# A change to a kernel

A Trainium2 kernel in raw Bass. Each change is traced through the code before it is run; then its result is given, and at the end why.

## The inputs

From the reference program:

~~~python
D_MODEL = 2048
BATCH = 1
SEQ = 256
DEPTH = 1
CHUNK = 64
EPS = 1e-6
M_HEADS = 8
M_HEAD_DIM = D_MODEL // M_HEADS
M_WIDTH = M_HEADS * M_HEAD_DIM
M_CONV = 4
A_HEADS = 8
A_QK_DIM = D_MODEL // (2 * A_HEADS * 2) * 2
A_V_DIM = 2 * A_QK_DIM
A_QK_WIDTH = A_HEADS * 2 * A_QK_DIM
A_WIDTH = A_HEADS * A_V_DIM
Q_BLOCK = 128
ALIBI_SLOPES = 2.0 ** (-8.0 * np.arange(1, A_HEADS + 1) / A_HEADS)
D_FF = 5632
FF_CONV = 3
IN_SIZES = (2 * M_WIDTH,
            M_WIDTH,
            M_WIDTH,
            2 * M_HEADS,
            A_QK_WIDTH,
            A_QK_WIDTH,
            A_WIDTH,
            2 * D_MODEL)
IN_TOTAL = int(sum(IN_SIZES))
IN_SPLITS = [int(s) for s in np.cumsum(IN_SIZES)[:-1]]
kernel_name = 'hybrid_mlstm_diffattn_convffn'
_drawn_inputs = setup_inputs
def setup_inputs(seed: int = 0) -> dict:
    key = jax.random.key(seed)
    ks = jax.random.split(key, 24)
    f32 = jnp.float32
    def nrm(k, shape, scale):
        return jax.random.normal(k, shape, f32) * scale
    def gain(k, n):
        return 1.0 + nrm(k, (DEPTH, n), 0.02)
    b_i = nrm(ks[3], (DEPTH, M_HEADS), 0.1)
    b_f = jnp.linspace(3.0, 6.0, M_HEADS, dtype=f32)[None, :] + nrm(ks[4], (DEPTH, M_HEADS), 0.1)
    return {
        'x': nrm(ks[0], (BATCH, SEQ, D_MODEL), 1.0),
        'g_pre_mix': gain(ks[1], D_MODEL),
        'w_in': nrm(ks[2], (DEPTH, D_MODEL, IN_TOTAL), D_MODEL ** -0.5),
        'b_gates': jnp.concatenate([b_i, b_f], axis=-1),
        'm_conv_w': nrm(ks[5], (DEPTH, M_CONV, 2 * M_WIDTH), M_CONV ** -0.5),
        'm_conv_b': nrm(ks[6], (DEPTH, 2 * M_WIDTH), 0.02),
        'm_head_norm': gain(ks[7], M_WIDTH),
        'lambda_q1': nrm(ks[8], (DEPTH, A_QK_DIM), 0.1),
        'lambda_k1': nrm(ks[9], (DEPTH, A_QK_DIM), 0.1),
        'lambda_q2': nrm(ks[10], (DEPTH, A_QK_DIM), 0.1),
        'lambda_k2': nrm(ks[11], (DEPTH, A_QK_DIM), 0.1),
        'a_head_norm': gain(ks[12], A_WIDTH),
        'w_branch_m': nrm(ks[13], (DEPTH, M_WIDTH, D_MODEL), M_WIDTH ** -0.5),
        'w_branch_a': nrm(ks[14], (DEPTH, A_WIDTH, D_MODEL), A_WIDTH ** -0.5),
        'w_out': nrm(ks[15], (DEPTH, D_MODEL, D_MODEL), D_MODEL ** -0.5),
        'g_post_mix': gain(ks[16], D_MODEL),
        'g_pre_ffn': gain(ks[17], D_MODEL),
        'w_up': nrm(ks[18], (DEPTH, D_MODEL, 2 * D_FF), D_MODEL ** -0.5),
        'ffn_conv_w': nrm(ks[19], (DEPTH, FF_CONV, 2 * D_FF), FF_CONV ** -0.5),
        'ffn_conv_b': nrm(ks[20], (DEPTH, 2 * D_FF), 0.02),
        'w_down': nrm(ks[21], (DEPTH, D_FF, D_MODEL), D_FF ** -0.5),
        'g_post_ffn': gain(ks[22], D_MODEL),
    }
def setup_inputs(seed=0):
    import zlib
    import numpy as np
    out = dict(_drawn_inputs(seed))
    spreads = {}
    factors = {'m_conv_b': 8.0,
     'm_head_norm': 6.09,
     'a_head_norm': 4.23,
     'g_post_mix': 3.504,
     'g_pre_ffn': 3.415,
     'ffn_conv_b': 3.428,
     'g_post_ffn': 4.887}
    for name, (base, spread) in spreads.items():
        noise = np.random.default_rng([zlib.crc32(name.encode()), seed]).standard_normal(out[name].shape)
        drawn = base * np.exp(spread * noise) if base else spread * noise
        out[name] = __import__('jax').numpy.asarray(drawn.astype(out[name].dtype))
    for name, factor in factors.items():
        out[name] = (out[name] * factor).astype(out[name].dtype)
    return out
~~~

## The kernel

This version passes the check below. Parts that the changes do not touch are left out, as marked.

~~~python
from contextlib import ExitStack
import numpy as np
import concourse.bass as bass
from concourse import mybir
F32 = mybir.dt.float32
F32R = mybir.dt.float32r
ALU = mybir.AluOpType
ACT = mybir.ActivationFunctionType
AX_X = mybir.AxisListType.X
ds = bass.ds
P = 128
T = 256
TB = T // P
D = 2048
KT = D // P
# ... lines 16 to 63 left out
HALF = D // 2
# ... lines 65 to 93 left out
def build_layer(nc, x, w_in, w_branch_m, w_branch_a, w_out, g_post_mix, w_up, w_down, g_post_ffn,
# ... lines 95 to 106 left out
    ctx = ExitStack()
    with ctx:
        def sb(name, shape, dt=F32, stack=ctx):
            return stack.enter_context(nc.sbuf_tensor(name, shape, dt))
        def sem(name):
            return ctx.enter_context(nc.semaphore(name))
        raw = sb("raw", [P, RING, UNIT])
        w_hi = sb("w_hi", [P, RING * PITCH], F32R)
        w_lo = sb("w_lo", [P, RING * PITCH], F32R)
        sb("h_shift", [P, 16])
        h = sb("h", [P, 2 * KT * T + 16], F32R)
        h_hi, h_lo = (h[:, i * KT * T:(i + 1) * KT * T].rearrange("p (k t) -> p k t", t=T) for i in range(2))
        chan = sb("chan", [P, C_ALL])
        shp = sb("shp", [P, S_ALL])
        stat = sb("stat", [P, 16])
        terms = sb("terms", [P, 3, 4])
        ident = shp[:, S_ID:S_ID + P]
        mix = ExitStack()
        gm = sb("gm", [P, KT, T], stack=mix)
        hm_hi = sb("hm_hi", [P, KT, T], F32R, stack=mix)
        hm_lo = sb("hm_lo", [P, KT, T], F32R, stack=mix)
        ha_hi = sb("ha_hi", [P, KT, T], F32R, stack=mix)
        ha_lo = sb("ha_lo", [P, KT, T], F32R, stack=mix)
        heads = ExitStack()
        qT = sb("qT", [P, 4, T], stack=heads)
        kT = sb("kT", [P, 4, T], stack=heads)
        v_hi = sb("v_hi", [P, TB, 2, V_PITCH], F32R, stack=heads)
        sb("v_shift", [P, 16], stack=heads)
        v_lo = sb("v_lo", [P, TB, 2, V_PITCH], F32R, stack=heads)
        og = sb("og", [P, 4, T], stack=heads)
        neg_g = sb("neg_g", [P, HEADS, T], stack=heads)
        prob = sb("prob", [P, 4, 384], stack=heads)
        at_hi = sb("at_hi", [P, AT_ALL], F32R, stack=heads)
# ... lines 140 to 145 stand in the diff
        ss = sb("ss", [P, 16], stack=heads)
        mx = sb("mx", [P, 2, 2, 2], stack=heads)
        sm = sb("sm", [P, 2, 2, 2], stack=heads)
        den2 = sb("den2", [P, 2, 2], stack=heads)
        floor2 = sb("floor2", [P, 2, 2], stack=heads)
        heads.close()
        branch = ExitStack()
        y = sb("y", [P, KT, T], stack=branch)
        ga = sb("ga", [P, 4, T], stack=branch)
        y_tmp = sb("y_tmp", [P, 4, T], stack=branch)
        sb("ks_shift", [P, 16], stack=branch)
        ks_hi = sb("ks_hi", [P, RING, T], F32R, stack=branch)
        ks_lo = sb("ks_lo", [P, RING, T], F32R, stack=branch)
        branch.close()
        mix.close()
        x1 = sb("x1", [P, TB, D])
        act = sb("act", [P, FT, T])
        gpost = sb("gpost", [P, 1, D])
        sb("gap", [P, 5 * KT * T - TB * D - FT * T - D])
        xn = sb("xn", [P, TB, D])
        gate = xn[:, 0, :].rearrange("p (t c) -> p t c", c=T)
        poly = xn[:, 1, :].rearrange("p (t c) -> p t c", c=T)
        ps = ctx.enter_context(nc.psum_tensor("ps", [P, 8, 512], F32))
        raw_loaded = [sem(f"raw_loaded{i}") for i in range(RING)]
        first_loaded = sem("first_loaded")
        raw_free = sem("raw_free")
        hi_done = sem("hi_done")
        lo_done = raw_free
        pe_done = sem("pe_done")
        x_loaded = [sem(f"x_loaded{i}") for i in range(len(ROW_PIECES))]
        ident_loaded = sem("ident_loaded")
        chan_loaded = sem("chan_loaded")
        tables_loaded = sem("tables_loaded")
        wif_loaded = sem("wif_loaded")
        lam_loaded = sem("lam_loaded")
        chan_ready = sem("chan_ready")
        x_ms = sem("x_ms")
        x_sum = sem("x_sum")
        x_rs = sem("x_rs")
        xn_ready = [sem(f"xn_ready{b}") for b in range(TB)]
        h_psum = sem("h_psum")
        h_hi_done = sem("h_hi_done")
        first_hi = sem("first_hi")
        first_lo = sem("first_lo")
        h_done = sem("h_done")
        wif_h = sem("wif_h")
        wif_ready = sem("wif_ready")
        gates_psum = sem("gates_psum")
        gates_lo = sem("gates_lo")
        gates_sb = sem("gates_sb")
        gates_log = sem("gates_log")
        wif_zero = sem("wif_zero")
        pool_step = sem("pool_step")
        gate_io2 = sem("gate_io2")
        gates_ready = sem("gates_ready")
        lam_dots = sem("lam_dots")
        lam_exp = sem("lam_exp")
        lam_ready = sem("lam_ready")
        read_act = sem("read_act")
        read_dve = sem("read_dve")
        conv_bias = sem("conv_bias")
# ... lines 207 to 212 stand in the diff
        a_exp = sem("a_exp")
        a_prob = sem("a_prob")
        a_probT = sem("a_probT")
        a_probT_sb = sem("a_probT_sb")
        a_at_lo = sem("a_at_lo")
        a_num = sem("a_num")
        a_ss = sem("a_ss")
        a_rs = sem("a_rs")
        a_on = sem("a_on")
        a_onT = sem("a_onT")
        a_hi = sem("a_hi")
        a_done = sem("a_done")
        m_arg = sem("m_arg")
        m_w = sem("m_w")
        m_score = sem("m_score")
        m_at = sem("m_at")
        m_at_hi = sem("m_at_hi")
        m_at_lo = sem("m_at_lo")
        m_num = sem("m_num")
        m_ss = sem("m_ss")
        m_d2 = sem("m_d2")
        m_rs = sem("m_rs")
        m_on = sem("m_on")
        m_onT = sem("m_onT")
        m_gated = sem("m_gated")
        m_hi = sem("m_hi")
        m_done = sem("m_done")
        ga_read = sem("ga_read")
        bm_read = sem("bm_read")
        ba_read = sem("ba_read")
        y_ready = sem("y_ready")
        ks_h = sem("ks_h")
# ... lines 245 to 312 left out
        def _(sp):
# ... lines 314 to 317 left out
            def chunk_unit(u, view, col):
                k = 2 * (u % UNITS_CHUNK)
                return raw[:, u % RING, :].rearrange("p (k c) -> p k c", k=2), view[:, k:k + 2, ds(col, 512)]
            def rows_loads(turns, per_turn, base, view):
# ... lines 322 to 325 left out
                with sp.Fori(1, turns - 1) as turn:
                    for u in range(per_turn):
                        k, half = rows_place(u, False)
                        load(turn * per_turn + (base + u), u % RING,
                             (raw[:, u % RING:u % RING + 1, :],
                              view[:, ds(turn * 4 + k, 1), half * UNIT:(half + 1) * UNIT]))
# ... lines 332 to 367 left out
        def _(pool):
# ... lines 369 to 384 left out
            nc.gpsimd.memset(hm_hi[:, :, 0:P].bitcast(F32), 0.0).then_inc(wif_zero, 1)
# ... lines 386 to 398 left out
            then(nc.gpsimd.tensor_tensor(a0[:, PADS:], a0[:, PADS:], gate_log, ALU.subtract))
# ... lines 400 to 404 left out
            then(nc.gpsimd.tensor_tensor(iT, iT, F, ALU.subtract))
            then(nc.gpsimd.tensor_scalar(g0[:, PADS:], iT, 0.0, None, ALU.max))
            src, dst = g0, g1
            for k in (1, 2, 4, 8, 16, 32, 64, 128):
                then(nc.gpsimd.tensor_tensor(rise, src[:, PADS - k:384 - k], src[:, PADS:], ALU.subtract))
# ... lines 410 to 442 left out
        def _(scalar):
            def copy(out_ap, in_ap, scale=1.0):
                return nc.scalar.activation(out_ap, in_ap, ACT.Copy, scale=scale)
            def split(n4, n, slot, at):
                scalar.wait_ge(raw_loaded[slot], n4 * 16 + 16)
                scalar.wait_ge(pe_done, n + 1)
                copy(w_hi[:, at:at + UNIT], raw[:, slot, :]).then_inc(hi_done, 1)
# ... lines 450 to 452 left out
            def banks(lo, n, k):
                return ps[:, lo:lo + n, :].rearrange("p b (t c) -> p (b t) c", c=k)
            def norm_tiles(count, gain, between):
                for k in range(KT):
# ... lines 457 to 460 left out
                    ins = copy(h_hi[:, k, :], ps[:, tile_bank(k), k % 2 * T:k % 2 * T + T],
# ... lines 462 to 464 left out
            def split_first(c, done):
# ... lines 466 to 468 left out
                copy(w_hi[:, at:at + 512], raw[:, 0, c:c + 512]).then_inc(done, 1)
# ... lines 470 to 473 left out
            nc.scalar.sem_inc(read_act, 2)
# ... lines 475 to 477 left out
            for i in range(len(ROW_PIECES)):
                scalar.wait_ge(x_loaded[i], 16)
                squares(row_piece(gm_rows, i), i, ROW_PIECES[i], ha_hi[:].rearrange("p t c -> p (t c)"), X_MS, x_ms)
            scalar.wait_ge(wif_loaded, 16)
            scalar.wait_ge(wif_zero, 1)
            copy(hm_hi[:, :, 0:HEADS], wif_raw[:, :, 0:HEADS])
            copy(hm_hi[:, :, F_ROW:F_ROW + HEADS], wif_raw[:, :, HEADS:]).then_inc(wif_h, 1)
# ... lines 485 to 492 left out
            lams = on[:].rearrange("p a b c -> p (a b c)")
            scalar.dma_start(lams[:, 0:4 * QKD], lambdas.partition_broadcast(P)).then_inc(lam_loaded, 16)
            def gate_rows():
                scalar.wait_ge(gates_psum, 1)
                for part, row in ((iT, LO_ROW), (f_lo, LO_ROW + F_ROW)):
                    ins = nc.scalar.activation(part, ps[row:row + HEADS, 7, 0:T], ACT.Identity,
                                               bias=chan[row:row + HEADS, C_GB:C_GB + 1])
                ins.then_inc(gates_lo, 1)
            def gate_exponents():
                scalar.wait_ge(gates_sb, 1)
                nc.scalar.activation(gate_log, fT, ACT.Abs)
                scalar.drain()
                nc.scalar.activation(gate_log, gate_log, ACT.Exp, scale=-1.0)
                scalar.wait_ge(lam_dots, 1)
                nc.scalar.activation(lam[:, 0:2], lam[:, 0:2], ACT.Exp).then_inc(lam_exp, 1)
                scalar.drain()
                nc.scalar.activation(gate_log, gate_log, ACT.Ln, bias=1.0).then_inc(gates_log, 1)
                scalar.wait_ge(chan_loaded, 32)
                scalar.wait_ge(chan_ready, 1)
            def conv_terms(g, c, pair, dst, tiles):
                for t in tiles:
                    tile = g * 4 + (t + (KT if c == 4 else 0))
                    nc_in = ps[:, 2 * pair + t // 2, t % 2 * T:t % 2 * T + T]
                    ins = nc.scalar.activation(dst[:, t, :], nc_in, ACT.Identity, bias=chan[:, ds(tile + C_MCB, 1)],
                                               scale=chan[:, ds(tile + (C_MCW + 96), 1)])
                ins.then_inc(conv_bias, 1)
            def mix_turn(g, first):
                for u in range(U_MIX):
                    if u or not first:
                        split_ahead(g, U_MIX, BASE_MIX, u, home_mix)
                    if first and u == 3:
                        gate_rows()
                    if first and u == 5:
# ... lines 526 to 535 stand in the diff
                    if u in (20, 22):
                        j = (u - 20) // 2
                        scalar.wait_ge(a_max, g * 2 + (j + 1))
                        for m in range(2):
                            for blk, (c0, c1) in enumerate(((0, 128), (128, 384))):
                                ins = nc.scalar.activation(prob[:, 2 * j + m, c0:c1], prob[:, 2 * j + m, c0:c1], ACT.Exp,
                                                           bias=mx[:, j, blk, m:m + 1], scale=SCALE_A,
                                                           accum_out=sm[:, j, blk, m:m + 1])
                        ins.then_inc(a_exp, 1)
                    if u == 25:
                        scalar.wait_ge(a_probT, g + 1)
                        copy(two_blocks(at_hi), ps[:, 4:6, 0:2 * P])
                        copy(last_block(at_hi), ps[:, 4:6, 2 * P:3 * P]).then_inc(a_probT_sb, 1)
                    if u == 28:
                        scalar.wait_ge(a_num, g + 1)
                        for j in range(2):
                            for b in range(TB):
# ... lines 553 to 558 stand in the diff
                            ins = nc.scalar.activation(ha_hi[:, ds(g * 4 + t, 1), :],
                                                       ps[:, 4 + t // 2:5 + t // 2, t % 2 * T:t % 2 * T + T], ACT.Copy,
                                                       scale=chan[:, ds(g * 4 + (C_GAH + t), 1)])
                        ins.then_inc(a_hi, 1)
                    if u in (31, 32, 39, 40):
                        c = 3 if u < 35 else 4
                        dst = qT if c == 3 else kT
                        t0 = 0 if u % 8 == 7 else 2
                        if t0 == 0:
                            scalar.wait_ge(pe_done, g * U_MIX + units_done(u))
                        conv_terms(g, c, c % 2, dst, (t0, t0 + 1))
                    if u in (34, 43):
                        dst = qT if u == 34 else kT
                        scalar.wait_ge(conv_sum, g * 4 + (2 if u == 34 else 4))
                        nc.scalar.activation(prob[:].rearrange("p a b -> p (a b)")[:, 0:4 * T],
                                             dst[:].rearrange("p t c -> p (t c)"), ACT.Tanh, scale=0.5).then_inc(conv_tanh, 1)
                    if u == 45:
                        scalar.wait_ge(m_arg, g + 1)
                        for j in range(2):
                            for b, (c0, c1) in enumerate(((0, 256), (256, 384))):
                                ins = nc.scalar.activation(prob[:, j, c0:c1], prob[:, j, c0:c1], ACT.Exp,
                                                           bias=um[:, 0, b, ds(g * 2 + j, 1)])
                        ins.then_inc(m_w, 1)
                    if u == 47:
                        scalar.wait_ge(pe_done, g * U_MIX + units_done(u))
                        copy(v_hi[:, :, :, 0:HD], ps[:, 2:4, :].rearrange("p b (j c) -> p b j c", j=2)).then_inc(read_act, 1)
                    if u == 48:
                        scalar.wait_ge(m_at, g + 1)
                        copy(two_blocks(at_hi), prob[:, 2:4, 0:2 * P])
                        copy(last_block(at_hi), prob[:, 2:4, 2 * P:3 * P]).then_inc(m_at_hi, 1)
                    if u == 52:
                        scalar.wait_ge(m_num, g + 1)
# ... lines 591 to 595 left out
                        nc.scalar.activation(floor2[:], um[:, 1, :, ds(g * 2, 2)].rearrange("p b j -> p j b"), ACT.Exp,
                                             scale=-2.0).then_inc(m_ss, 1)
                    if u == 55:
                        scalar.wait_ge(pe_done, g * U_MIX + units_done(u))
                        nc.scalar.activation(og[:], banks(0, 2, T), ACT.Tanh, scale=0.5).then_inc(read_act, 1)
                    if u == 59:
                        scalar.wait_ge(m_gated, g + 2)
                        tmp = prob[:].rearrange("p a b -> p (a b)")[:, 0:4 * T].rearrange("p (t c) -> p t c", c=T)
                        for t in range(4):
                            ins = nc.scalar.activation(hm_hi[:, ds(g * 4 + t, 1), :], tmp[:, t:t + 1, :], ACT.Copy,
                                                       scale=chan[:, ds(g * 4 + (C_GMH + t), 1)])
                        ins.then_inc(m_hi, 1)
                    if u == 63:
                        scalar.wait_ge(pe_done, g * U_MIX + units_done(u))
                        nc.scalar.activation(gm[:, ds(g * 4, 4), :], banks(2, 2, T), ACT.Tanh, scale=0.5).then_inc(read_act, 1)
# ... lines 611 to 613 left out
            def first_tiles(src, scale, ready):
                scalar.wait_ge(*ready)
                for k in range(RING):
                    copy(ks_hi[:, k:k + 1, :], src[:, k:k + 1, :], scale=scale).then_inc(ks_h, 1)
            def branch_turn(g, last):
                for u in range(U_BR):
                    split_ahead(g, U_BR, BASE_BR, u, away)
                    if u == 7:
                        scalar.wait_ge(pe_done, g * U_BR + units_done(BASE_BR + u))
                        scalar.wait_ge(y_ready, g + 1)
                        nc.scalar.activation(ga[:], banks(4, 2, T), ACT.Tanh, scale=0.5).then_inc(ga_read, 1)
# ... lines 625 to 629 left out
            def split_last(first_unit, u):
# ... lines 631 to 634 left out
                copy(last_split(u)[0], raw[:, u % RING, :]).then_inc(hi_done, 1)
            def rows_phase(turns, per_turn, base, src, scale, src_ready, then_load, rest=None):
                if rest:
                    rest()
                def turn(g, first, last):
                    for u in range(per_turn):
# ... lines 641 to 648 left out
                        if k:
                            copy(ks_hi[:, k % RING:k % RING + 1, :], src[:, ds(g * 4 + k, 1), :], scale=scale).then_inc(ks_h, 1)
# ... lines 651 to 669 left out
            def first_up_split(u):
                scalar.wait_ge(raw_loaded[u], BASE_UP // RING * 16 + 16)
                copy(w_hi[:, away(u):away(u) + UNIT], raw[:, u, :]).then_inc(hi_done, 1)
# ... lines 673 to 685 left out
            def up_terms(g, first_tile, pair, dst):
                for t in range(4):
                    tile = g * 4 + (first_tile + t)
                    ins = nc.scalar.activation(dst[:, t, :], ps[:, 2 * pair + t // 2, t % 2 * T:t % 2 * T + T], ACT.Identity,
                                               bias=chan[:, ds(tile + C_FCB, 1)], scale=chan[:, ds(tile + (C_FCW + 176), 1)])
# ... lines 691 to 725 left out
        def _(vec):
            def stt(out_ap, in0, scalar, in1, op0, op1):
                return nc.vector.scalar_tensor_tensor(out=out_ap, in0=in0, scalar=scalar, in1=in1, op0=op0, op1=op1)
            def split(n, slot, at):
                vec.wait_ge(hi_done, n + 1)
                nc.vector.tensor_tensor(w_lo[:, at:at + UNIT], raw[:, slot, :],
                                        w_hi[:, at:at + UNIT].bitcast(F32), ALU.subtract).then_inc(lo_done, 1)
# ... lines 733 to 735 left out
            def norm_tiles(count, gain, between):
                for k in range(KT):
# ... lines 738 to 741 left out
                    stt(h_lo[:, k, :], ps[:, tile_bank(k), k % 2 * T:k % 2 * T + T], chan[:, gain + k:gain + k + 1],
                        h_hi[:, k, :].bitcast(F32), ALU.mult, ALU.subtract).then_inc(h_done, 1)
# ... lines 744 to 776 left out
            def split_first(c, hi, lo):
                at = away(0) + c
                vec.wait_ge(hi, 1)
                nc.vector.tensor_tensor(w_lo[:, at:at + 512], raw[:, 0, c:c + 512], w_hi[:, at:at + 512].bitcast(F32),
                                        ALU.subtract).then_inc(lo, 1)
# ... lines 782 to 788 left out
                normed(1, gm_rows, gm_rows, 0, (Q2,))
            def split_two():
                split(2, 2, away(2))
                normed(0, gm_rows, gm_rows, 0, (Q3,))
                normed(1, gm_rows, gm_rows, 0, (Q3,))
            def wif_parts():
                vec.wait_ge(wif_h, 1)
                for col, c0 in ((0, 0), (F_ROW, HEADS)):
                    ins = nc.vector.tensor_tensor(hm_hi[:, :, LO_ROW + col:LO_ROW + col + HEADS], wif_raw[:, :, c0:c0 + HEADS],
                                                  hm_hi[:, :, col:col + HEADS].bitcast(F32), ALU.subtract)
                ins.then_inc(wif_ready, 1)
            split_first(0, first_hi, first_lo)
            normed(1, gm_rows, gm_rows, 0, (Q0_REST,))
            norm_tiles(0, C_GPM, {2: split_second_half, 4: split_one, 6: split_two, 12: lambda: split(3, 3, away(3))})
            def gate_sums():
                vec.wait_ge(gates_lo, 1)
                nc.vector.tensor_tensor(iT, ps[0:HEADS, 7, 0:T], iT, ALU.add)
                nc.vector.tensor_tensor(fT, ps[F_ROW:F_ROW + HEADS, 7, 0:T], f_lo, ALU.add).then_inc(gates_sb, 1)
            lams = on[:].rearrange("p a b c -> p (a b c)")
            def lambda_dots():
                nc.vector.tensor_scalar(chan[:, C_GMH:C_GMH + KT], chan[:, C_GMH:C_GMH + KT], 0.5, None, ALU.mult)
                nc.vector.tensor_scalar(chan[:, C_GAH:C_GAH + KT], chan[:, C_GAH:C_GAH + KT], 1.0 - LAM_INIT, None,
                                        ALU.mult).then_inc(chan_ready, 1)
                vec.wait_ge(lam_loaded, 16)
                nc.vector.tensor_tensor(lams[:, 512:768], lams[:, 0:256], lams[:, 256:512], ALU.mult)
                vec.drain()
                nc.vector.reduce_sum(lam[:, 0:2], lams[:, 512:768].rearrange("p (a c) -> p a c", a=2), AX_X).then_inc(lam_dots, 1)
            def lambda_full():
                vec.wait_ge(lam_exp, 1)
                stt(lam[:, 2:3], lam[:, 1:2], -LAM_INIT, lam[:, 0:1], ALU.add, ALU.subtract)
                vec.wait_ge(chan_loaded, 32)
                vec.wait_ge(tables_loaded, 16)
# ... lines 821 to 826 stand in the diff
                        tile = g * 4 + (first_tile + t)
                        off = t % 2 * T
                        ins = stt(dst[:, t, j:], ps[:, 2 * pair + t // 2, off:off + T - j],
                                  chan[:, ds(tile + (weight + (taps - 1 - j) * stride), 1)], dst[:, t, j:], ALU.mult, ALU.add)
                    if j < taps - 1:
                        vec.drain()
                return ins
            def mix_turn(g, first):
                for u in range(U_MIX):
                    if u or not first:
                        split_ahead(g, U_MIX, BASE_MIX, u, home_mix)
                    if first and u == 3:
                        gate_sums()
                    if first and u == 4:
# ... lines 841 to 846 stand in the diff
                        stt(prob[:, 2 * j:2 * j + 2, :], alibi, shp[:, ds(g * 2 + (S_SLOPE + j), 1)],
                            ps[:, 4 + 2 * j:6 + 2 * j, 0:384], ALU.mult, ALU.add)
                        vec.drain()
                        nc.vector.reduce_max(mx[:, j, 0, :], prob[:, 2 * j:2 * j + 2, 0:128], AX_X)
                        nc.vector.reduce_max(mx[:, j, 1, :], prob[:, 2 * j:2 * j + 2, 128:384], AX_X)
                        vec.drain()
                        nc.vector.tensor_scalar(mx[:, j, :, :], mx[:, j, :, :], -SCALE_A, None, ALU.mult).then_inc(a_max, 1)
                    if u in (21, 23):
                        j = (u - 21) // 2
                        vec.wait_ge(a_exp, g * 2 + (j + 1))
                        nc.vector.reciprocal(sm[:, j, :, :], sm[:, j, :, :])
                        vec.drain()
                        nc.vector.tensor_scalar(sm[:, j, :, 1:2], sm[:, j, :, 1:2], lam[:, 2:3], None, ALU.mult)
                        for blk, (c0, c1) in enumerate(((0, 128), (128, 384))):
                            nc.vector.tensor_scalar(prob[:, 2 * j, c0:c1], prob[:, 2 * j, c0:c1], sm[:, j, blk, 0:1], None, ALU.mult)
                        vec.drain()
                        for blk, (c0, c1) in enumerate(((0, 128), (128, 384))):
                            ins = stt(prob[:, 2 * j, c0:c1], prob[:, 2 * j + 1, c0:c1], sm[:, j, blk, 1:2],
                                      prob[:, 2 * j, c0:c1], ALU.mult, ALU.add)
                        ins.then_inc(a_prob, 1)
                    if u in (24, 48):
                        vec.wait_ge(read_act, g * 6 + (5 if u == 24 else 6))
                        rows = ps[:, 0:2, :] if u == 24 else ps[:, 2:4, :]
                        nc.vector.tensor_tensor(v_lo[:, :, :, 0:HD], rows.rearrange("p b (j c) -> p b j c", j=2),
                                                v_hi[:, :, :, 0:HD].bitcast(F32), ALU.subtract).then_inc(v_lo_done, 1)
                    if u == 26:
                        vec.wait_ge(a_probT_sb, g + 1)
                        nc.vector.tensor_tensor(two_blocks(at_lo), ps[:, 4:6, 0:2 * P], two_blocks(at_hi).bitcast(F32), ALU.subtract)
                        nc.vector.tensor_tensor(last_block(at_lo), ps[:, 4:6, 2 * P:3 * P], last_block(at_hi).bitcast(F32),
                                                ALU.subtract).then_inc(a_at_lo, 1)
                    if u == 49:
                        vec.wait_ge(m_at_hi, g + 1)
                        nc.vector.tensor_tensor(two_blocks(at_lo), prob[:, 2:4, 0:2 * P], two_blocks(at_hi).bitcast(F32), ALU.subtract)
                        nc.vector.tensor_tensor(last_block(at_lo), prob[:, 2:4, 2 * P:3 * P], last_block(at_hi).bitcast(F32),
                                                ALU.subtract).then_inc(m_at_lo, 1)
# ... lines 882 to 888 left out
                    if u == 38:
                        vec.wait_ge(a_hi, g + 1)
                        for t in range(4):
                            ins = stt(ha_lo[:, ds(g * 4 + t, 1), :], ps[:, 4 + t // 2:5 + t // 2, t % 2 * T:t % 2 * T + T],
                                      chan[:, ds(g * 4 + (C_GAH + t), 1)], ha_hi[:, ds(g * 4 + t, 1), :].bitcast(F32),
                                      ALU.mult, ALU.subtract)
                        ins.then_inc(a_done, 1)
                    if u in (31, 33, 39, 41):
# ... lines 897 to 899 left out
                        ins = conv_taps(g, c, c % 2, qT if c == 3 else kT, (t0, t0 + 1), 4, (c - 3) * KT, C_MCW, 32)
# ... lines 901 to 903 left out
                    if u in (35, 44):
                        dst = (qT if u == 35 else kT)[:].rearrange("p t c -> p (t c)")
                        vec.wait_ge(conv_tanh, g * 2 + (1 if u == 35 else 2))
                        stt(dst, flat[:, 0:4 * T], 1.0, dst, ALU.add, ALU.mult).then_inc(qk_ready, 1)
                    if u == 44:
                        vec.drain()
                        vec.wait_ge(gates_ready, 80)
                        for j in range(2):
                            row = neg_g[:, ds(g * 2 + j, 1), :]
# ... lines 913 to 933 left out
                    if u == 59:
                        vec.wait_ge(m_onT, g + 1)
                        vec.wait_ge(read_act, g * 6 + 7)
                        stt(flat[:, 0:4 * T].rearrange("p (a b) -> p a b", a=2), og[:].rearrange("p (a t) c -> p a (t c)", a=2),
                            1.0, ps[:, 4:6, :], ALU.add, ALU.mult).then_inc(m_gated, 1)
                    if u == 60:
                        vec.wait_ge(m_hi, g + 1)
                        tmp = flat[:, 0:4 * T].rearrange("p (t c) -> p t c", c=T)
                        for t in range(4):
                            ins = stt(hm_lo[:, ds(g * 4 + t, 1), :], tmp[:, t:t + 1, :], chan[:, ds(g * 4 + (C_GMH + t), 1)],
                                      hm_hi[:, ds(g * 4 + t, 1), :].bitcast(F32), ALU.mult, ALU.subtract)
# ... lines 945 to 950 left out
            def branch_sum(g):
# ... lines 952 to 955 left out
                nc.vector.tensor_tensor(y[:, ds(g * 4, 4), :], y[:, ds(g * 4, 4), :], y_tmp[:], ALU.add).then_inc(y_ready, 1)
            def tile_rest(src, scale, k, slot, count):
                vec.wait_ge(ks_h, count)
                stt(ks_lo[:, slot:slot + 1, :], src[:, k, :], scale, ks_hi[:, slot:slot + 1, :].bitcast(F32),
                    ALU.mult, ALU.subtract).then_inc(ks_done, 1)
# ... lines 961 to 963 left out
            def branch_turn(g, last):
                for u in range(U_BR):
# ... lines 966 to 968 left out
                    if u == 15:
                        vec.wait_ge(pe_done, g * U_BR + units_done(BASE_BR + u))
                        vec.wait_ge(read_act, 6 * TURNS_MIX + 2)
                        stt(halves(y[:, ds(g * 4, 4), :]), halves(gm[:, ds(g * 4, 4), :]), 1.0, ps[:, 0:2, :],
# ... lines 973 to 978 left out
            def split_last(first_unit, u):
                vec.wait_ge(hi_done, first_unit + u + 1)
                hi, lo = last_split(u)
                nc.vector.tensor_tensor(lo, raw[:, u % RING, :], hi.bitcast(F32), ALU.subtract).then_inc(lo_done, 1)
            def rows_phase(turns, per_turn, base, src, scale, tiles_before, rest, late_rest=None):
                rest()
                def turn(g, first, last):
                    for u in range(per_turn):
# ... lines 987 to 993 left out
                        if k:
                            tile_rest(src, scale, ds(g * 4 + k, 1), k % RING, g * 4 + (tiles_before + k + 1))
# ... lines 996 to 1043 left out
            def value_tail(g):
# ... lines 1045 to 1047 left out
                stt(act[:, ds(g * 4, 4), :], gate[:, 0:4, :], 0.5, gate[:, 4:8, :], ALU.mult, ALU.mult).then_inc(act_ready, 1)
# ... lines 1049 to 1084 left out
        def _(pe):
            def three(out_ap, stat_hi, stat_lo, mov_hi, mov_lo, start, stop):
                nc.tensor.matmul(out_ap, stat_hi, mov_hi, start=start, stop=False, skip_group_check=True)
                nc.tensor.matmul(out_ap, stat_hi, mov_lo, start=False, stop=False, skip_group_check=True)
                return nc.tensor.matmul(out_ap, stat_lo, mov_hi, start=False, stop=stop, skip_group_check=True)
            def ready(n):
                pe.wait_ge(lo_done, n + 1 + RING)
            def unit_channels(u, pair, a_hi_t, a_lo_t, rows=range(2)):
                for kk in rows:
                    k = 2 * (u % UNITS_CHUNK) + kk
                    for t in range(4):
                        c = away(u) + kk * 512 + t * P
                        last = three(ps[:, 2 * pair + t // 2, t % 2 * T:t % 2 * T + T],
# ... lines 1098 to 1101 left out
            def unit_tokens(u, pair):
                for kk in range(2):
                    k = 2 * (u % UNITS_CHUNK) + kk
                    c = level_h(u) + kk * 512
                    for b in range(TB):
                        last = three(ps[:, 2 * pair + b, :], h_hi[:, k, b * P:(b + 1) * P], h_lo[:, k, b * P:(b + 1) * P],
# ... lines 1108 to 1138 left out
            def head_values(j, place):
                for b, parts in ((0, ((0, 0),)), (1, ((1, 0), (2, 1)))):
                    for i, (part, s) in enumerate(parts):
                        out_ap = place(b)
                        n = out_ap.shape[1]
                        last = three(out_ap, block(at_hi, j, part), block(at_lo, j, part),
                                     v_hi[:, s, j, 0:n], v_lo[:, s, j, 0:n], start=i == 0, stop=i == len(parts) - 1)
                return last
            def heads_out():
                for t in range(4):
                    for b in range(TB):
                        last = nc.tensor.transpose(ps[:, 4 + t // 2, t % 2 * T + b * P:t % 2 * T + (b + 1) * P],
                                                   on[:, b, t // 2, t % 2 * P:(t % 2 + 1) * P], ident)
                return last
            nc.tensor.sem_inc(pe_done, RING)
            pe.wait_ge(ident_loaded, 16)
            for i in range(18):
                nc.tensor.transpose(ps[:, 0, 0:P], ident, ident)
            for k in range(FIRST):
                tile(gm_rows, 0, k, 0)
            again(gm_rows, 6, FIRST)
            for k in range(4):
                tile(gm_rows, 0, k, 1)
            GATE_TILES = {1: range(4), 2: range(4, 8), 3: range(8, KT)}
            def gate_tile(k):
                pe.wait_ge(h_done, k + 1)
                nc.tensor.matmul(ps[:, 7, 0:T], hm_hi[:, k, 0:P], h_hi[:, k, :], start=k == 0, stop=False, skip_group_check=True)
                return nc.tensor.matmul(ps[:, 7, 0:T], hm_hi[:, k, 0:P], h_lo[:, k, :], start=False, stop=k == KT - 1,
                                        skip_group_check=True)
            for g in range(TURNS_MIX):
                for u in range(U_MIX):
                    c = u // UNITS_CHUNK
                    if u % UNITS_CHUNK == 0:
                        if c in (4, 7):
                            pe.wait_ge(v_lo_done, g * 2 + (1 if c == 4 else 2))
                        if c in (5, 6):
# ... lines 1175 to 1180 stand in the diff
                        for k in GATE_TILES[u]:
                            last = gate_tile(k)
                        if k == KT - 1:
                            last.then_inc(gates_psum, 1)
                    if g == 0 and u == 0:
                        pe.wait_ge(first_lo, 1)
                        pe.wait_ge(h_done, 1)
                        unit_channels(0, 0, h_hi, h_lo, range(0, 1))
                        for k in range(4, FIRST):
                            tile(gm_rows, 0, k, 1)
                        ready(0)
                        pe.wait_ge(h_done, 2)
                        unit_channels(0, 0, h_hi, h_lo, range(1, 2))
                        continue
                    if g == 0 and u == 1:
                        ready(1)
                        unit_channels(1, 0, h_hi, h_lo, range(0, 1))
                        tiles_before(gm_rows, 0, 1)
                        unit_channels(1, 0, h_hi, h_lo, range(1, 2))
                        continue
                    if g == 0 and u == 2:
                        tiles_before(gm_rows, 0, 2)
                    ready(g * U_MIX + (BASE_MIX + u))
                    if c in (2, 5):
                        unit_tokens(u, c % 2)
                    else:
# ... lines 1207 to 1219 stand in the diff
                        pe.wait_ge(a_prob, g * 2 + 2)
                        for j in range(2):
                            for b in range(3):
                                last = nc.tensor.transpose(ps[:, 4 + j, b * P:(b + 1) * P], prob[:, 2 * j, b * P:(b + 1) * P], ident)
                        last.then_inc(a_probT, 1)
                    if u == 27:
                        pe.wait_ge(a_at_lo, g + 1)
                        pe.wait_ge(v_lo_done, g * 2 + 1)
                        for j in range(2):
                            last = head_values(j, lambda b: ps[:, 6 + j, b * HD:(b + 1) * HD])
                        last.then_inc(a_num, 1)
                    if u == 34:
                        pe.wait_ge(a_on, g + 1)
# ... lines 1233 to 1245 stand in the diff
                        pe.wait_ge(v_lo_done, g * 2 + 2)
                        for j in range(2):
                            last = head_values(j, lambda b: ps[:, 4 + 2 * j + b, 0:HD + 2])
                        last.then_inc(m_num, 1)
                    if u == 58:
                        pe.wait_ge(m_on, g + 1)
                        heads_out().then_inc(m_onT, 1)
            with pe.Fori(0, TURNS_BR) as g:
                for u in range(U_BR):
                    c = u // UNITS_CHUNK
                    if u == 0:
                        pe.wait_ge(ga_read, g + 1)
                        pe.wait_ge(m_gated, TURNS_MIX + 1)
                    if u == 8:
                        pe.wait_ge(bm_read, g + 1)
                        pe.wait_ge(read_act, 6 * TURNS_MIX + 1)
                        pe.wait_ge(m_done, TURNS_MIX)
                    if u == 16:
                        pe.wait_ge(ba_read, g + 1)
                        pe.wait_ge(read_act, 6 * TURNS_MIX + 2)
                        pe.wait_ge(a_done, TURNS_MIX)
                    ready(g * U_BR + (BASE_BR + u))
                    unit_channels(u, (2, 0, 1)[c], *((h_hi, h_lo), (hm_hi, hm_lo), (ha_hi, ha_lo))[c])
            def rows_unit(u, b, first, last, banks=range(2)):
                kslot, half = rows_place(u, first or last)
                at = away(u) if first and u < LOOKAHEAD else level_ks(u)
                hi, lo = last_split(u) if last else (w_hi[:, at:at + UNIT], w_lo[:, at:at + UNIT])
                for part in (ks_hi, ks_lo):
                    for n in banks:
                        a = part[:, kslot, b * P:(b + 1) * P]
                        o = ps[:, 4 * b + half * 2 + n, :]
                        ins = nc.tensor.matmul(o, a, hi[:, n * 512:(n + 1) * 512],
# ... lines 1278 to 1283 left out
            def rows_phase(turns, per_turn, base, tiles_before, bank_waits):
# ... lines 1285 to 1300 left out
                for i, (b, c0, n) in enumerate(PIECES):
                    banks = range(c0 % HALF // 512, (c0 % HALF + n) // 512)
                    for u in range(c0 // HALF * RING, (c0 // HALF + 1) * RING):
                        if b == 0:
                            waits(turns - 1, u, False, True)
                        ins = rows_unit(u, b, False, True, banks)
# ... lines 1307 to 1366 left out
~~~

## The check

Each version is built for the chip and then run in the instruction-level simulator with its race detector on. The run must end, and the outputs must be finite and agree with the reference within bounds. A version can fail by a data race, a semaphore race, a deadlock, NaN or inf, wrong values, a read of memory that it has not written, or a refusal by the build. The simulator fills memory that was never written with NaN and refuses most reads of bytes that still belong to an earlier tile. The race detector takes semaphore waits and drains, with what follows from them, as order. Queue order serves between TensorE's matmuls and transposes, except in the row-tile case below; on another engine it does not order a compute instruction's write after an earlier compute instruction's read, whatever the distance. It also counts as data races, when nothing orders them, two engines on one PSUM bank and 32-partition quadrant, reads included; two matmuls from different row tiles of one tiling mode into one bank and quadrant; and two Pool instructions in which different Q7 cores both read or both write the same 16 partitions, the cores being counted from each operand's start partition. A wait on an engine's compute instruction covers its earlier compute instructions. Most reads of SBUF or PSUM bytes last written under another tensor's name are refused, padding included.

## Change 1, to the kernel above

~~~diff
--- before.py
+++ after.py
@@ -140,6 +140,8 @@
         sb("on_shift", [P, 16], stack=heads)
         with ExitStack() as under_on:
             at_lo = sb("at_lo", [P, AT_ALL], F32R, stack=under_on)
+        with ExitStack() as under_on:
+            m_k0 = sb("m_k0", [P, 2, 4, P], F32R, stack=under_on)
         on = sb("on", [P, TB, 2, HD], stack=heads)
         um = sb("um", [P, 2, TB, HEADS], stack=heads)
         lam = sb("lam", [P, 4], stack=heads)
@@ -207,6 +209,11 @@
         conv_sum = sem("conv_sum")
         conv_tanh = sem("conv_tanh")
         qk_ready = sem("qk_ready")
+        qk_hi = sem("qk_hi")
+        qk_lo = sem("qk_lo")
+        mq_hi = sem("mq_hi")
+        mk_hi = sem("mk_hi")
+        m_lo = sem("m_lo")
         v_lo_done = sem("v_lo_done")
         a_score = sem("a_score")
         a_max = sem("a_max")
@@ -526,10 +533,12 @@
                         gate_exponents()
                     if u == 7:
                         scalar.wait_ge(pe_done, g * U_MIX + units_done(u))
-                        copy(qT[:], banks(0, 2, T)).then_inc(read_act, 1)
+                        copy(hm_hi[:, ds(g * 4, 4), 0:P], banks(0, 2, T)[:, :, P:T]).then_inc(qk_hi, 1)
+                        copy(qT[:, :, 0:P], banks(0, 2, T)[:, :, 0:P]).then_inc(read_act, 1)
                     if u == 15:
                         scalar.wait_ge(pe_done, g * U_MIX + units_done(u))
-                        copy(kT[:], banks(2, 2, T)).then_inc(read_act, 1)
+                        copy(ha_hi[:, ds(g * 4, 4), :], banks(2, 2, T)).then_inc(qk_hi, 1)
+                        copy(kT[:, :, 0:P], banks(2, 2, T)[:, :, 0:P]).then_inc(read_act, 1)
                     if u == 23:
                         scalar.wait_ge(pe_done, g * U_MIX + units_done(u))
                         copy(v_hi[:, :, :, 0:HD], ps[:, 0:2, :].rearrange("p b (j c) -> p b j c", j=2)).then_inc(read_act, 1)
@@ -553,6 +562,12 @@
                                 ins = nc.scalar.activation(on[:, b, j, :], ps[:, 6 + j, b * HD:b * HD + HD], ACT.Square,
                                                            scale=float(HD) ** -0.5, accum_out=ss[:, 2 * j + b:2 * j + b + 1])
                         ins.then_inc(a_ss, 1)
+                    if u == 36:
+                        scalar.wait_ge(qk_ready, g * 2 + 1)
+                        copy(hm_hi[:, ds(g * 4, 4), :], qT[:]).then_inc(mq_hi, 1)
+                    if u == 44:
+                        scalar.wait_ge(qk_ready, g * 2 + 2)
+                        copy(m_k0[:, 0, :, :], kT[:, :, 0:P]).then_inc(mk_hi, 1)
                     if u == 37:
                         scalar.wait_ge(a_onT, g + 1)
                         for t in range(4):
@@ -821,6 +836,8 @@
             alibi = shp[:, S_ALIBI:S_ALIBI + 384].unsqueeze(1).broadcast_to([P, 2, 384])
             tri = shp[:, S_TRI:S_TRI + P].unsqueeze(1).broadcast_to([P, 2, P])
             flat = prob[:].rearrange("p a b -> p (a b)")
+            def tiles_of(pair):
+                return ps[:, 2 * pair:2 * pair + 2, :].rearrange("p b (t c) -> p (b t) c", c=T)
             def conv_taps(g, c, pair, dst, tiles, taps, first_tile, weight, stride):
                 for j in range(1, taps):
                     for t in tiles:
@@ -841,6 +858,22 @@
                         lambda_dots()
                     if first and u == 7:
                         lambda_full()
+                    if u == 8:
+                        vec.wait_ge(qk_hi, g * 2 + 1)
+                        nc.vector.tensor_tensor(hm_lo[:, ds(g * 4, 4), 0:P], tiles_of(0)[:, :, P:T],
+                                                hm_hi[:, ds(g * 4, 4), 0:P].bitcast(F32), ALU.subtract).then_inc(qk_lo, 1)
+                    if u == 15:
+                        vec.wait_ge(qk_hi, g * 2 + 2)
+                        nc.vector.tensor_tensor(ha_lo[:, ds(g * 4, 4), :], tiles_of(1),
+                                                ha_hi[:, ds(g * 4, 4), :].bitcast(F32), ALU.subtract).then_inc(qk_lo, 1)
+                    if u == 37:
+                        vec.wait_ge(mq_hi, g + 1)
+                        nc.vector.tensor_tensor(hm_lo[:, ds(g * 4, 4), :], qT[:], hm_hi[:, ds(g * 4, 4), :].bitcast(F32),
+                                                ALU.subtract).then_inc(m_lo, 1)
+                    if u == 45:
+                        vec.wait_ge(mk_hi, g + 1)
+                        nc.vector.tensor_tensor(m_k0[:, 1, :, :], kT[:, :, 0:P], m_k0[:, 0, :, :].bitcast(F32),
+                                                ALU.subtract).then_inc(m_lo, 1)
                     if u in (18, 20):
                         j = (u - 18) // 2
                         vec.wait_ge(a_score, g * 2 + (j + 1))
@@ -1175,6 +1208,8 @@
                             pe.wait_ge(read_dve, g * 2 + (c - 4))
                         else:
                             pe.wait_ge(read_act, g * 6 + (c + 1 if c < 5 else 6))
+                        if c in (2, 3):
+                            pe.wait_ge(qk_lo, g * 2 + (c - 1))
                     if g == 0 and u in GATE_TILES:
                         if u == 1:
                             pe.wait_ge(wif_ready, 1)
@@ -1207,13 +1242,16 @@
                         unit_channels(u, c % 2, h_hi, h_lo)
                     if u == 17:
                         pe.wait_ge(read_act, g * 6 + 4)
+                        pe.wait_ge(qk_lo, g * 2 + 2)
                         pe.wait_ge(m_gated, g + 1)
                         pe.wait_ge(gates_sb, 1)
                         for j in range(2):
                             for m in range(2):
                                 q, k = qT[:, 2 * j + m, :], kT[:, 2 * j + m, :]
+                                t = 4 * g + 2 * j + m
                                 bank = 4 + 2 * j + m
-                                nc.tensor.matmul(ps[:, bank, P:P + T], q[:, P:T], k[:, 0:T], start=True, stop=True)
+                                three(ps[:, bank, P:P + T], hm_hi[:, t, 0:P], hm_lo[:, t, 0:P], ha_hi[:, t, :], ha_lo[:, t, :],
+                                      start=True, stop=True)
                                 last = nc.tensor.matmul(ps[:, bank, 0:P], q[:, 0:P], k[:, 0:P], start=True, stop=True)
                             last.then_inc(a_score, 1)
                     if u == 24:
@@ -1233,13 +1271,16 @@
                         heads_out().then_inc(a_onT, 1)
                     if u == 46:
                         pe.wait_ge(qk_ready, g * 2 + 2)
+                        pe.wait_ge(m_lo, g * 2 + 2)
                         pe.wait_ge(a_done, g + 1)
                         for j in range(2):
-                            for s in range(2):
-                                for dt in range(2):
-                                    last = nc.tensor.matmul(ps[:, 4 + j, (0, 256)[s]:(256, 384)[s]],
-                                                            kT[:, 2 * j + dt, s * P:(s + 1) * P], qT[:, 2 * j + dt, s * P:T],
-                                                            start=dt == 0, stop=dt == 1)
+                            for dt in range(2):
+                                t = 2 * j + dt
+                                three(ps[:, 4 + j, 0:T], m_k0[:, 0, t, :], m_k0[:, 1, t, :], hm_hi[:, 4 * g + t, :],
+                                      hm_lo[:, 4 * g + t, :], start=dt == 0, stop=dt == 1)
+                            for dt in range(2):
+                                last = nc.tensor.matmul(ps[:, 4 + j, T:T + P], kT[:, 2 * j + dt, P:T], qT[:, 2 * j + dt, P:T],
+                                                        start=dt == 0, stop=dt == 1)
                         last.then_inc(m_score, 1)
                     if u == 51:
                         pe.wait_ge(m_at_lo, g + 1)
~~~

### Trace

1. Hunks in order.
- Adds `m_k0` [P,2,4,P] F32R in a scope closed at once, after `at_lo`'s scope and before `on`.
- Adds semaphores `qk_hi`, `qk_lo`, `mq_hi`, `mk_hi`, `m_lo`.
- ScalarE u=7, 15: banks 0-1 go to `hm_hi[4g:4g+4, 0:P]`, banks 2-3 to `ha_hi[4g:4g+4]`; `qT`, `kT` get only columns 0:P.
- ScalarE u=36: `qT` to `hm_hi`; u=44: `kT[:, :, 0:P]` to `m_k0[:, 0]`.
- Helper `tiles_of`.
- VectorE u=8, 15, 37, 45: the low parts in `hm_lo`, `ha_lo`, `m_k0[:, 1]`.
- PE waits `qk_lo` at u=16 and u=24.
- PE u=17: `three` into `ps[:, bank, P:P+T]`.
- PE u=46: waits `m_lo`, `three` into `ps[:, 4+j, 0:T]`.

2. Space. `m_k0` is 2·4·128·4 = 4096 bytes; `on` is 2·2·256·4 = 4096 bytes. Both scopes close before `on` is allocated, so `at_lo`, `m_k0` and `on` start at one address. No growth.

3. Names on the shared bytes. Per turn: `at_lo` written at VectorE u=26, read at PE u=27; `on` written at u=28, read at PE u=34; `m_k0` written at u=44/45, read at PE u=46; `at_lo` rewritten at u=49. Each read follows a write under its own name. Order for ScalarE u=44's write: `wait_ge(a_onT)` at u=37 follows `heads_out`, and ScalarE's own Square into `on` reaches it through `a_ss`, `a_on`, `a_onT` (middle links left out). VectorE u=45 inherits this via `mk_hi`. The u=49 write of `at_lo` waits `m_at_hi`, behind `m_at`, whose producer is left out; it is built from the scores signalled by `m_score`, after PE's `m_k0` reads.

4. Counts. `qk_hi` rises twice a turn: VectorE waits 1, 2 (g=0), 3, 4 (g=1), 7, 8 (g=3). `qk_lo` likewise: c=2 waits 2g+1, c=3 waits 2g+2. `m_lo` reaches 2g+2 after u=45. `mq_hi`, `mk_hi` wait g+1. Each semaphore has one incrementing engine, and every waited value is reached. Can `qk_lo` run past a wait? The second increment of turn 0 needs `qk_hi` 2, which needs chunk 1 done, before PE u=16; both come from VectorE in queue order, so value 1 means the u=8 instruction.

5. Cycles. PE u=16 needs VectorE u=8, which needs ScalarE u=7, which needs `pe_done` for chunk 0. PE u=17 needs VectorE u=15, then ScalarE u=15, then chunk 1. PE u=46 needs VectorE u=45, ScalarE u=44, `qk_ready` from VectorE u=44, `conv_tanh` from ScalarE u=43. ScalarE u=36 needs VectorE u=35, which needs ScalarE u=34. VectorE u=15 blocks until PE ends unit 15, whose split was issued earlier by `split_ahead`. Every chain points backwards, so no deadlock.

6. First turn and the gate weights. `hm_hi[:, 0:4, 0:P]` holds gate weights read by `gate_tile` at PE u=1. ScalarE u=3 runs `gate_rows` with `wait_ge(gates_psum, 1)`, so the u=7 overwrite follows all gate matmuls. ScalarE's own writes there were signalled by `wif_h`, and VectorE's `wif_parts` by `wif_ready`, both waited on upstream of PE. `ha_hi` as scratch for `squares` is covered by the `x_ms` chain into `h`. Later turns touch tiles 4g..4g+3 (12..15 in the last).

7. Reuse of `hm_hi`/`hm_lo`/`ha_*` within a turn. ScalarE u=36 overwrites `hm_hi`, read by PE u=17 and VectorE u=8: ScalarE waited `a_max` at u=20, 22, which follows `a_score`, which follows `qk_lo`. u=37's `ha_hi` write is covered the same way. u=59's `hm_hi` write waits `m_gated`, after `m_onT` at PE u=58, after u=46. `qT` is rewritten at the next u=7 after `pe_done`, later than PE u=46's `m_lo` wait. These close.

8. PSUM, banks 0-1 at u=7/8. ScalarE issues two reads:
`copy(hm_hi[...], banks(0, 2, T)[:, :, P:T]).then_inc(qk_hi, 1)` then `copy(qT[:, :, 0:P], banks(0, 2, T)[:, :, 0:P]).then_inc(read_act, 1)`.
VectorE u=8 does `vec.wait_ge(qk_hi, g * 2 + 1)` and reads `tiles_of(0)[:, :, P:T]`, banks 0-1, all 128 partitions. The wait covers the first copy and earlier ScalarE work, not the second copy. Does another wait cover it? VectorE's `split` at the head of u=8 waits `hi_done` for the unit of its own `split_ahead(…, u, …)`. ScalarE issues its u=8 split after both u=7 copies. The `split_ahead` bodies are left out, but both engines call it with identical arguments, and `split(n)` waits `hi_done >= n+1`, the matching ScalarE copy. If so, ScalarE's u=8 split increments `hi_done` after the `qT` copy, and a wait on an engine's compute instruction covers its earlier compute instructions. The u=8 placement is then ordered.

9. PSUM, banks 2-3 at u=15. ScalarE at u=15: split first, then `copy(ha_hi…, banks(2, 2, T)).then_inc(qk_hi, 1)`, then `copy(kT[:, :, 0:P], banks(2, 2, T)[:, :, 0:P]).then_inc(read_act, 1)`. VectorE's new block is also at u=15: its split waits for ScalarE's u=15 split, which precedes both copies; then `wait_ge(qk_hi, g*2+2)` covers only the `ha_hi` copy; then it reads `tiles_of(1)`, banks 2-3. There is no `read_act` wait in VectorE before u=24. In the other direction, ScalarE's `kT` copy waits on nothing from VectorE after u=15. For g=0: `qk_hi` becomes 2, ScalarE starts the `kT` copy, and VectorE starts its subtract, both reading banks 2 and 3, quadrants 0-3. The Trainium skill, "PSUM — Partial Sum Buffer", states that ScalarE and VectorE on one bank and quadrant collide even when both read and the columns differ, and the check counts that as a data race. Only a VectorE split lagging differently from ScalarE's could order them, and a lag would put the waited `hi_done` earlier or equal in a matched pipeline, not after the `kT` copy. The pair is unordered in every turn.

10. Accumulation. u=17: `three` completes its group in `bank` before the `start=True` matmul into columns 0:P, which clears bits but keeps data. u=46: the 0:T group ends before the T:T+P group starts. Values match the old products: stationary q[P:T] against k[0:T]; k[0:P] against q[0:T]. Shapes are 128×128 by 128×256.

11. Partial `qT`, `kT`. Attention reads only columns 0:P of them now. `conv_terms` rewrites whole tiles at u=31/32 and 39/40 before full reads. F32R operands are written by ScalarE and VectorE with F32R outputs, read through `bitcast(F32)` on VectorE, one PSUM input per instruction.

12. Weighing. No build refusal, deadlock or unwritten read was found. Step 8 closes only through the unprinted split pairing; step 9 stays open on the printed lines: ScalarE's `kT` copy and VectorE's `ha_lo` subtract read banks 2-3 with no order, first at g=0, u=15. The forecast is a data race, a PSUM bank conflict.

Verdict before the run: it fails with a data race (chance of passing: 14 in 100).

### Result

The version failed with a data race.

~~~text
PsumBankConflict: PSUM bank conflict (core 0): DVE READ(ps) and the earlier Activation READ(ps) both use PSUM bank 2, partitions 0-31, and nothing orders them: the earlier instruction is Activation instruction #59 and engine DVE is only synchronized with Activation instructions through #58.
Prior Instruction I-1527 : ACT Activation out=[dt.float32@kT_set:[[1024, 128], [256, 4], [1, 128]]] in=[dt.float32@ps_set+1024:[[4096, 128], [256, 4], [1, 128]], 0, 1, 0] func=ActivationFunctionType.Copy  update:S[read_act]++1
Current Instruction I-3590 : DVE TensorTensor wait:S[qk_hi]>=2 out=[dt.float32r@ha_lo_set:[[4096, 128], [1, 1024]]] in=[dt.float32@ps_set+1024:[[4096, 128], [1, 1024]], dt.float32@ha_hi_set:[[4096, 128], [1, 1024]]] op=AluOpType.subtract  update:S[qk_lo]++1
~~~

## Trying a fix

Step 9 found it: Activation #59 is the `kT` copy, #58 the `ha_hi` copy that `qk_hi` >= 2 covers, and DVE reads bank 2 beside #59. The counted copy must come last; swapping adds no wait. The pair at u=7 has the same shape.

~~~diff
--- before.py
+++ after.py
@@ -534,10 +534,10 @@
                     if u == 7:
                         scalar.wait_ge(pe_done, g * U_MIX + units_done(u))
+                        copy(qT[:, :, 0:P], banks(0, 2, T)[:, :, 0:P]).then_inc(read_act, 1)
                         copy(hm_hi[:, ds(g * 4, 4), 0:P], banks(0, 2, T)[:, :, P:T]).then_inc(qk_hi, 1)
-                        copy(qT[:, :, 0:P], banks(0, 2, T)[:, :, 0:P]).then_inc(read_act, 1)
                     if u == 15:
                         scalar.wait_ge(pe_done, g * U_MIX + units_done(u))
+                        copy(kT[:, :, 0:P], banks(2, 2, T)[:, :, 0:P]).then_inc(read_act, 1)
                         copy(ha_hi[:, ds(g * 4, 4), :], banks(2, 2, T)).then_inc(qk_hi, 1)
-                        copy(kT[:, :, 0:P], banks(2, 2, T)[:, :, 0:P]).then_inc(read_act, 1)
                     if u == 23:
                         scalar.wait_ge(pe_done, g * U_MIX + units_done(u))
~~~

Each `qk_hi` value now covers both ScalarE reads of its bank pair before VectorE reads it. `read_act` then no longer covers the `hm_hi` or `ha_hi` copy, but PE at u=16, 17 and 24 also waits `qk_lo`, which follows both. Counts and space are unchanged. The remaining risk is a later fault that this one hid, such as the shared bytes of `m_k0` or the left-out scratch uses, so a pass is likely but not certain. Chance of passing: 82 in 100.

The patched version passed the check.

The run confirms the two swaps together, not each alone; the patched version was not run on a chip. They cure the fault and give up the overlap of VectorE's subtract with the `kT` copy. "The counted copy must come last" is too strong: `vec.wait_ge(read_act, g * 6 + 4)` before the u=15 subtract would also order it. "which follows both" fails at u=16: `qk_lo` at `g * 2 + 1` follows only the `hm_hi` copy.

## Why change 1 failed

The deciding rule is that two engines on one PSUM bank and quadrant must be ordered, reads included. The check states it, and the Trainium skill, "PSUM — Partial Sum Buffer", measured it on trn2. Before the change the `qT` and `kT` copies had no VectorE subtract beside them, and the similar `v_lo` subtract waits on `read_act`, which ScalarE's one read there carries.

A chip would be harmed whenever the two reads overlap: the page reports `PSUM_COLLISION` (status 1004) and wrong data for colliding readers (not run on a chip).

The trace in hindsight. Step 9 decided it, and it holds.

Step 8 rested on the left-out `split_ahead` bodies. VectorE meets its u=8 read first, and the message reports bank 2 and not bank 0, so that read was likely ordered through `hi_done`. The patched version orders it through `qk_hi` as well. Step 9's remark on split lag also rested on those bodies, and "through #58" settles it. Step 3 relied on left-out producers of `a_on` and `m_at`. The patched version keeps those lines and passes the simulator's check.

To carry over. When one ScalarE read of a PSUM bank is split into two and VectorE then reads the same bank, check every ScalarE read that shares a bank and quadrant with it. Either what VectorE waits on covers that read, or that read is itself ordered after VectorE's. An increment on the copy whose output VectorE consumes is not enough when another read follows it unordered.
